# Crossed first blocks for the layer-0 up-projection, and a tile-by-tile interleaved start of crossed streams

A Trainium2 kernel in raw Bass, reviewed for correctness before it was run.

## The reference

~~~python
import math
import jax, jax.numpy as jnp
from jax import lax
import numpy as np
D_MODEL = 2048
BATCH = 1
SEQ = 256
DEPTH = 2
N_MIXERS = 2
N_ATTN_LAYERS = (DEPTH + 1) // 2
N_SSM_LAYERS = DEPTH // 2
N_HEADS = 16
HEAD_DIM = D_MODEL // N_HEADS
DILATED_GROUPS = ((128, 1), (512, 4), (2048, 16))
N_DGROUPS = len(DILATED_GROUPS)
ATTN_BLOCK = 128
QK_COLS = N_DGROUPS * N_HEADS * HEAD_DIM
V_COLS = N_HEADS * HEAD_DIM
ATTN_IN_COLS = 2 * QK_COLS + V_COLS
SSM_GROUP = 16
SSM_NGROUPS = D_MODEL // SSM_GROUP
SSM_STATE = 64
STEP_MIN = 0.001
STEP_MAX = 0.1
D_FF = 5632
CONV_W = 3
EPS = 1e-6
kernel_name = "hybrid_dilated_attn_s5_convffn_adaln"
def rms_norm(x, g):
    xf = x.astype(jnp.float32)
    y = xf * lax.rsqrt(jnp.mean(xf * xf, axis=-1, keepdims=True) + EPS)
    return (y * g.astype(jnp.float32)).astype(x.dtype)
def alibi_slopes():
    return 2.0 ** (-8.0 * jnp.arange(1, N_HEADS + 1, dtype=jnp.float32) / N_HEADS)
def dilated_branch(q, k, v, window, dilation):
    B, T, H, dh = q.shape
    blk = ATTN_BLOCK
    span = window // dilation
    L = -(-T // dilation)
    nb = -(-L // blk)
    Lp = nb * blk
    Tp = Lp * dilation
    def to_classes(a):
        a = jnp.pad(a, ((0, 0), (0, Tp - T), (0, 0), (0, 0)))
        a = a.reshape(B, Lp, dilation, H, dh).transpose(0, 2, 1, 3, 4)
        return a.reshape(B, dilation, nb, blk, H, dh)
    def with_prev(a):
        prev = jnp.pad(a, ((0, 0), (0, 0), (1, 0), (0, 0), (0, 0), (0, 0)))[:, :, :-1]
        return jnp.concatenate([prev, a], axis=3)
    qb = to_classes(q)
    kk = with_prev(to_classes(k))
    vv = with_prev(to_classes(v))
    s = jnp.einsum('brnqhc,brnkhc->brnhqk', qb, kk,
                   preferred_element_type=jnp.float32) * (HEAD_DIM ** -0.5)
    qi = jnp.arange(blk)[:, None]
    kj = jnp.arange(2 * blk)[None, :]
    dist = blk + qi - kj
    nidx = jnp.arange(nb)[:, None, None]
    valid = (dist >= 0) & (dist <= span) & (nidx * blk + kj - blk >= 0)
    bias = -alibi_slopes()[:, None, None] * (dist * dilation).astype(jnp.float32)
    s = jnp.where(valid[:, None], s + bias, -jnp.inf)
    m = jnp.max(s, axis=-1, keepdims=True)
    e = jnp.exp(s - m)
    den = jnp.sum(e, axis=-1, keepdims=True)
    lse = (m + jnp.log(den))[..., 0]
    p = e / den
    o = jnp.einsum('brnhqk,brnkhc->brnqhc', p, vv.astype(jnp.float32))
    o = o.reshape(B, dilation, Lp, H, dh).transpose(0, 2, 1, 3, 4).reshape(B, Tp, H, dh)[:, :T]
    lse = lse.transpose(0, 1, 2, 4, 3).reshape(B, dilation, Lp, H).transpose(0, 2, 1, 3)
    lse = lse.reshape(B, Tp, H)[:, :T]
    return o, lse
def dilated_attention(h, w_in, w_out):
    B, T, _ = h.shape
    proj = h @ w_in
    q, k, v = jnp.split(proj, [QK_COLS, 2 * QK_COLS], axis=-1)
    q = q.reshape(B, T, N_DGROUPS, N_HEADS, HEAD_DIM)
    k = k.reshape(B, T, N_DGROUPS, N_HEADS, HEAD_DIM)
    v = v.reshape(B, T, N_HEADS, HEAD_DIM)
    outs, lses = [], []
    for g, (window, dilation) in enumerate(DILATED_GROUPS):
        o, l = dilated_branch(q[:, :, g], k[:, :, g], v, window, dilation)
        outs.append(o)
        lses.append(l)
    wts = jax.nn.softmax(jnp.stack(lses, axis=0), axis=0)
    o = sum(wts[g][..., None] * outs[g] for g in range(N_DGROUPS))
    return o.reshape(B, T, V_COLS).astype(h.dtype) @ w_out
def _ssm_combine(left, right):
    a1r, a1i, b1r, b1i = left
    a2r, a2i, b2r, b2i = right
    return (a2r * a1r - a2i * a1i,
            a2r * a1i + a2i * a1r,
            a2r * b1r - a2i * b1i + b2r,
            a2r * b1i + a2i * b1r + b2i)
def _s5_core(ug, lb_re, lb_im, bb_re, bb_im, c_re, c_im):
    T = ug.shape[0]
    bu_re = jnp.einsum('tgc,gpc->tgp', ug, bb_re)
    bu_im = jnp.einsum('tgc,gpc->tgp', ug, bb_im)
    ar = jnp.broadcast_to(lb_re, (T,) + lb_re.shape)
    ai = jnp.broadcast_to(lb_im, (T,) + lb_im.shape)
    _, _, xr, xi = lax.associative_scan(_ssm_combine, (ar, ai, bu_re, bu_im), axis=0)
    return jnp.einsum('tgp,gcp->tgc', xr, c_re) - jnp.einsum('tgp,gcp->tgc', xi, c_im)
def s5_mixer(h, w_in, log_step, a_re, a_im, b_re, b_im, c_re, c_im, d_skip, w_gate, w_out):
    B, T, _ = h.shape
    f32 = jnp.float32
    u = (h @ w_in).astype(f32)
    ug = u.reshape(B, T, SSM_NGROUPS, SSM_GROUP)
    step = jnp.exp(log_step.astype(f32))[:, None]
    lr, li = a_re.astype(f32), a_im.astype(f32)
    mag = jnp.exp(lr * step)
    ang = li * step
    lb_re = mag * jnp.cos(ang)
    lb_im = mag * jnp.sin(ang)
    nr, ni = lb_re - 1.0, lb_im
    den = lr * lr + li * li
    coef_re = ((nr * lr + ni * li) / den)[..., None]
    coef_im = ((ni * lr - nr * li) / den)[..., None]
    br, bi = b_re.astype(f32), b_im.astype(f32)
    bb_re = coef_re * br - coef_im * bi
    bb_im = coef_re * bi + coef_im * br
    cr, ci = c_re.astype(f32), c_im.astype(f32)
    y = lax.map(lambda us: _s5_core(us, lb_re, lb_im, bb_re, bb_im, cr, ci), ug)
    y = y.reshape(B, T, D_MODEL) + d_skip.astype(f32) * u
    g = jax.nn.gelu(y).astype(h.dtype)
    g = g * jax.nn.sigmoid(g @ w_gate)
    return g @ w_out
def conv_ffn(h, w_up, conv_w, conv_b, w_down):
    T = h.shape[1]
    a = h @ w_up
    ap = jnp.pad(a, ((0, 0), (CONV_W - 1, 0), (0, 0)))
    a = conv_b + sum(conv_w[j] * ap[:, j:j + T] for j in range(CONV_W))
    gate, up = jnp.split(a, 2, axis=-1)
    return (jax.nn.silu(gate) * up) @ w_down
def setup_inputs(seed: int = 0) -> dict:
    key = jax.random.key(seed)
    ks = iter(jax.random.split(key, 32))
    f32 = jnp.float32
    def nrm(shape, std):
        return std * jax.random.normal(next(ks), shape, f32)
    D, F, G, P, C = D_MODEL, D_FF, SSM_NGROUPS, SSM_STATE, SSM_GROUP
    NA, NB = N_ATTN_LAYERS, N_SSM_LAYERS
    x = nrm((BATCH, SEQ, D), 1.0)
    c = nrm((BATCH, D), 1.0)
    ada_w = nrm((DEPTH, D, 6 * D), 0.3 * D ** -0.5)
    ada_b = nrm((DEPTH, 6 * D), 0.01)
    norm1_g = 1.0 + nrm((DEPTH, D), 0.05)
    norm2_g = 1.0 + nrm((DEPTH, D), 0.05)
    attn_w_in = nrm((NA, D, ATTN_IN_COLS), D ** -0.5)
    attn_w_out = nrm((NA, V_COLS, D), V_COLS ** -0.5)
    ssm_w_in = nrm((NB, D, D), D ** -0.5)
    ssm_log_step = jax.random.uniform(next(ks), (NB, G), f32,
                                      minval=math.log(STEP_MIN), maxval=math.log(STEP_MAX))
    ssm_a_re = -0.5 * jnp.exp(nrm((NB, G, P), 0.05))
    ssm_a_im = jnp.pi * jnp.arange(P, dtype=f32) + nrm((NB, G, P), 0.01)
    ssm_b_re = nrm((NB, G, P, C), (2.0 * C) ** -0.5)
    ssm_b_im = nrm((NB, G, P, C), (2.0 * C) ** -0.5)
    ssm_c_re = nrm((NB, G, C, P), P ** -0.5)
    ssm_c_im = nrm((NB, G, C, P), P ** -0.5)
    ssm_d = nrm((NB, D), 0.5)
    ssm_w_gate = nrm((NB, D, D), D ** -0.5)
    ssm_w_out = nrm((NB, D, D), D ** -0.5)
    ffn_w_up = nrm((DEPTH, D, 2 * F), D ** -0.5)
    ffn_conv_w = nrm((DEPTH, CONV_W, 2 * F), CONV_W ** -0.5)
    ffn_conv_b = nrm((DEPTH, 2 * F), 0.01)
    ffn_w_down = nrm((DEPTH, F, D), F ** -0.5)
    final_norm_g = 1.0 + nrm((D,), 0.05)
    return {"x": x, "c": c, "ada_w": ada_w, "ada_b": ada_b,
            "norm1_g": norm1_g, "norm2_g": norm2_g,
            "attn_w_in": attn_w_in, "attn_w_out": attn_w_out,
            "ssm_w_in": ssm_w_in, "ssm_log_step": ssm_log_step,
            "ssm_a_re": ssm_a_re, "ssm_a_im": ssm_a_im,
            "ssm_b_re": ssm_b_re, "ssm_b_im": ssm_b_im,
            "ssm_c_re": ssm_c_re, "ssm_c_im": ssm_c_im,
            "ssm_d": ssm_d, "ssm_w_gate": ssm_w_gate, "ssm_w_out": ssm_w_out,
            "ffn_w_up": ffn_w_up, "ffn_conv_w": ffn_conv_w, "ffn_conv_b": ffn_conv_b,
            "ffn_w_down": ffn_w_down, "final_norm_g": final_norm_g}
def reference(x, c, ada_w, ada_b, norm1_g, norm2_g, attn_w_in, attn_w_out,
              ssm_w_in, ssm_log_step, ssm_a_re, ssm_a_im, ssm_b_re, ssm_b_im,
              ssm_c_re, ssm_c_im, ssm_d, ssm_w_gate, ssm_w_out,
              ffn_w_up, ffn_conv_w, ffn_conv_b, ffn_w_down, final_norm_g):
    cs = jax.nn.silu(c)
    for i in range(DEPTH):
        j = i // N_MIXERS
        mod = (cs @ ada_w[i] + ada_b[i])[:, None, :]
        sh1, sc1, g1, sh2, sc2, g2 = jnp.split(mod, 6, axis=-1)
        h = rms_norm(x, norm1_g[i]) * (1.0 + sc1) + sh1
        if i % N_MIXERS == 0:
            mix = dilated_attention(h, attn_w_in[j], attn_w_out[j])
        else:
            mix = s5_mixer(h, ssm_w_in[j], ssm_log_step[j], ssm_a_re[j], ssm_a_im[j],
                           ssm_b_re[j], ssm_b_im[j], ssm_c_re[j], ssm_c_im[j],
                           ssm_d[j], ssm_w_gate[j], ssm_w_out[j])
        x = x + g1 * mix
        h = rms_norm(x, norm2_g[i]) * (1.0 + sc2) + sh2
        x = x + g2 * conv_ffn(h, ffn_w_up[i], ffn_conv_w[i], ffn_conv_b[i], ffn_w_down[i])
    return rms_norm(x, final_norm_g)
_drawn_inputs = setup_inputs
def setup_inputs(seed=0):
    import zlib
    import numpy as np
    out = dict(_drawn_inputs(seed))
    spreads = {}
    factors = {'ada_b': 5.044,
     'norm1_g': 8.0,
     'norm2_g': 4.524,
     'ssm_log_step': 64.0,
     'ssm_a_re': 64.0,
     'ssm_a_im': 64.0,
     'ssm_b_re': 64.0,
     'ssm_b_im': 64.0,
     'ssm_c_re': 64.0,
     'ssm_c_im': 64.0,
     'ssm_w_gate': 8.0,
     'ffn_conv_b': 8.0}
    for name, (base, spread) in spreads.items():
        noise = np.random.default_rng([zlib.crc32(name.encode()), seed]).standard_normal(out[name].shape)
        drawn = base * np.exp(spread * noise) if base else spread * noise
        out[name] = __import__('jax').numpy.asarray(drawn.astype(out[name].dtype))
    for name, factor in factors.items():
        out[name] = (out[name] * factor).astype(out[name].dtype)
    return out
~~~

## The kernel before

This version passed the check below.

Parts that the change does not touch are left out, as marked.

~~~python
import functools
import math
from contextlib import ExitStack
import numpy as np
import concourse.bass as bass
from concourse import mybir
F32 = mybir.dt.float32
F32R = mybir.dt.float32r
I32 = mybir.dt.int32
ALU = mybir.AluOpType
ACT = mybir.ActivationFunctionType
AX = mybir.AxisListType
P = 128
D = 2048
T = 256
KT = D // P
HEADS = 16
GROUPS = ((128, 1), (512, 4), (2048, 16))
NG = len(GROUPS)
SCALE = P ** -0.5
F = 5632
FB = F // P
HALF = FB // 2
EPS = 1e-6
SG, SC, SP_ = 128, 16, 64
TILES = SG * SP_ // P
NEG = -1e30
PIECE = 8
HI_FIRST, LO_FIRST = 4, 4
LAG = 4
RAW = 8
S5_RAW = 4
MODW = 1024
FIRST_PARTS = (0, 2, 1, 3)
EARLY, EARLY_STEPS = 9, 21
HELD = ("qkv0", "qkv1")
MODB = MODW // P
ADA = 4
WIDE = {"qkv", "ssm_out", "up1a", "up1a_end", "down1a", "up1b", "up1b_end",
        "down1b"}
CHUNK = 4
NCH = T // CHUNK
class Stream:
    def __init__(self, name, base, blocks_before, slots, uses, count, pieces, ring, tight, ada, sum_due, take_due,
                 crossed):
        self.base, self.block0, self.count, self.pieces = base, blocks_before, count, pieces
# ... lines 47 to 67 left out
def plan():
    streams, uses, base, blocks = {}, [0] * RAW, 0, 0
    last_ring = RAW
    two = [(0, PIECE, False), (PIECE, PIECE, True)]
    down = [(0, 8, False), (8, 7, False), (15, 7, True)]
    def add(name, count, nblocks, parts, ring=RAW, ada=None, sum_due=None, take_due=None,
            crossed=0):
        nonlocal base, blocks, last_ring
        pieces = [(b, *p) for p in parts for b in range(crossed)]
        pieces += [(b, *p) for b in range(crossed, nblocks) for p in parts]
        s = Stream(name, base, blocks, None, uses, count, pieces, ring, min(ring, last_ring), ada, sum_due, take_due,
                   crossed)
        streams[name] = s
        base += count * s.length
        blocks += count * s.blocks
        for j in range(ring):
            uses[j] += count * (s.length // ring)
        last_ring = ring
        return s
    spread = lambda n, steps, s0=0: {s0 + s: [(0, k) for k in range(n) if k * steps // n == s] for s in range(steps)}
    add("qkv0", 1, 28, [(0, PIECE, True)], ring=7)
    add("qkv1", 1, 28, [(PIECE, PIECE, True)], ring=7, sum_due=28 + 10, take_due=28 + 13,
        ada=(4, {10 + 2 * k: [(0, k)] for k in range(8)}))
    add("qkv", 6, 14, two, ring=7, ada=(5, spread(16, 24), {j: [(-1, 8 + j)] if j < 8 else [(0, j - 8)]
                                                           for j in range(24)}))
    add("attn_out", 1, 16, two)
    add("up0a", 3, 12, two, ada=(11, spread(16, 20, 4), spread(16, 17, 7)), sum_due=24, take_due=27)
    add("up0a_end", 1, 8, two, ada=(14, {4 + k: [(0, k)] for k in range(12)}), sum_due=22, take_due=25)
    add("down0a", 1, 16, down, ada=(15, {j: [(-1, 12 + j)] for j in range(4)}))
    add("up0b", 3, 12, two, ada=(15, spread(16, 21), spread(16, 15, 6)))
    add("up0b_end", 1, 8, two, ada=(18, spread(16, 16)), sum_due=20, take_due=23)
    add("down0b", 1, 16, down, ada=(19, spread(16, 34, 6)), sum_due=42, take_due=45)
    add("ssm_in", 1, 16, two, ring=S5_RAW)
    add("gate", 1, 16, two, ring=S5_RAW, ada=(20, spread(16, 21, 8)), crossed=4)
    add("ssm_out", 1, 16, two, ada=(21, spread(16, 28)))
    add("up1a", 1, 20, two, ada=(22, spread(16, 36)))
    add("up1a_end", 1, 24, two, ada=(23, spread(16, 36, 4)), sum_due=44, take_due=47)
    add("down1a", 2, 8, down)
    add("up1b", 5, 8, two)
    add("up1b_end", 1, 4, two)
    add("down1b", 2, 8, down)
    return streams
def run_steps(eng, count, length, step, late, done=0, carry=None, keep=False):
    def body(i, first):
        for j in range(length):
            if not first or j >= done:
                step(i, j)
            if first:
# ... lines 116 to 120 left out
            for f in late.get(j, ()):
                f(i)
    carry = carry or {}
    assert all(due < length for due in carry)
    body(0, True)
# ... lines 126 to 148 left out
def build(nc, a, out):
    st = plan()
    ctx = ExitStack()
    with ctx:
        def sb(name, shape, dt=F32):
            return ctx.enter_context(nc.sbuf_tensor(name, [P, *shape], dt))
        def bank(name, shape):
            return ctx.enter_context(nc.psum_tensor(name, [P, *shape], F32))
        def sem(name):
            return ctx.enter_context(nc.semaphore(name))
        with nc.sbuf_tensor("before", [P, 2 * HALF * T + 2 * KT * T], F32) as before:
# ... lines 160 to 273 left out
        proj = [bank("proj0", [512]), bank("proj1", [512])]
        def home(s, b):
            if b < s.crossed:
                return proj[b // 2][:, b % 2 * T:b % 2 * T + T]
# ... lines 278 to 291 left out
        ef_d = nc.dram_tensor("ef_d", [KT, P, 256], F32, kind="Internal").ap()
        cw_d = nc.dram_tensor("cw_d", [KT, P, 4 * 2 * SC], F32, kind="Internal").ap()
        lam_d = nc.dram_tensor("lam_d", [2, KT, CHUNK * 512], F32, kind="Internal").ap()
        lamr_d = nc.dram_tensor("lamr_d", [KT, 2, SC, CHUNK * 512], F32, kind="Internal").ap()
        tab_d = nc.dram_tensor("tab_d", [KT, P, 512], F32, kind="Internal").ap()
        cp_d = nc.dram_tensor("cp_d", [KT, P, 640], F32, kind="Internal").ap()
        bp_d = nc.dram_tensor("bp_d", [KT, P, 512], F32, kind="Internal").ap()
        u_d = nc.dram_tensor("u_d", [KT, P * T], F32, kind="Internal").ap()
# ... lines 300 to 349 left out
        UPS = {"up0a": 0, "up0a_end": 18, "up0b": 22, "up0b_end": 40,
# ... lines 351 to 381 left out
        def _(sp):
# ... lines 383 to 389 left out
            def first_weights(j):
                s = st["qkv0"]
                sp.wait_ge(ada_summed, 21 + j)
                blk, k0, nk, _ = s.pieces[j]
                sp.dma_start(raw[:, j % s.ring, 0:nk * P], a["w_in"][blk // 7, blk % 7][:, k0 * P:(k0 + nk) * P]).then_inc(
                    raw_in[j % s.ring], 16)
            for n in range(2 * KT):
# ... lines 397 to 403 left out
            for j in range(2):
                for e in early_at(j):
                    early_piece(e)
            def weights(name, src, done=0):
                s = st[name]
                def load(i, j):
# ... lines 410 to 414 left out
                    ahead = s.tight if isinstance(i, int) and i == 0 and j < s.ring else s.ring
                    wait(sp, lo_ready, n - ahead + 1)
                    sp.dma_start(raw[:, j % s.ring, 0:nk * P], src(i, blk)[:, k0 * P:(k0 + nk) * P]).then_inc(
                        raw_in[j % s.ring], 16)
                    if s.ada:
                        part0 = s.ada[0]
                        for late_by, k in s.parts_at(i, j):
# ... lines 422 to 426 left out
                            wait(sp, ada_used, KT * (part - 4) + k - ADA + 1)
                            sp.dma_start(ada[:, k % ADA, :], a["ada_w"][i + part0 + late_by, k]).then_inc(
                                ada_in[k % ADA], 16)
                    if name == "qkv0":
# ... lines 431 to 458 left out
        def _(act):
# ... lines 460 to 463 left out
            for dst, src in ((ident, a["ident"]), (mean_w, a["mean_w"]), (mod_b, a["ada_b"]),
                             (gains, a["gains"]), (slopes, a["slopes"]), (own, a["own"]),
                             (not_first, a["not_first"]), (dskip, a["ssm_d"]), (lane, a["lane"])):
                act.dma_start(dst[:], src).then_inc(consts_in, 16)
            act.dma_start(c_raw, a["ssm_c"]).then_inc(consts_in, 16)
            act.wait_ge(x_in, 16)
# ... lines 470 to 488 left out
            def take_root(number):
                nc.scalar.activation(primer[:], ones[:, 0:1], ACT.Sqrt)
                act.wait_ge(norm_link, 5 * number + 1)
                nc.scalar.activation(root, meansq, ACT.Sqrt).then_inc(root_ready, 1)
            def norm(number, layer, shift, k0=0, nk=KT, root_taken=False, following=None):
                if number and not root_taken:
                    take_root(number)
# ... lines 496 to 501 left out
            def block_ready(s, i, b):
                act.wait_ge(piece_done, s.number(i, s.end_of[b]) + 1)
            act.wait_ge(lam_turned, 1)
            nc.scalar.activation(lam_t, lam_ps, ACT.Copy).then_inc(lam_copied, 1)
# ... lines 506 to 511 left out
            def load_rel(i):
                act.wait_ge(block_out, 28 + 3)
                act.dma_start(rel, a["rel"]).then_inc(rel_in, 16)
            def store_lam(i):
# ... lines 516 to 534 left out
            def evacuate(s, i0, hl, m):
                def f(i):
# ... lines 537 to 544 left out
                    if s.wide:
                        nc.scalar.activation(dst, proj[(7 * hl + m) % 2][:, T:2 * T], ACT.Copy).then_inc(q_tail, 1)
                        return
                    nc.scalar.activation(dst, proj[(7 * hl + m) % 2][:, 0:T], ACT.Copy).then_inc(block_out, 1)
                return f
            def hold(b):
                def f(i):
                    block_ready(st["qkv0"], i, b)
                    nc.scalar.activation(partial[b], proj[b % 2][:, 0:T], ACT.Copy).then_inc(block_out, 1)
                return f
            def exponentials(i0, hl):
# ... lines 556 to 567 left out
            def copy_p(i0, hl):
                def f(i):
                    head = 2 * (i + i0) + hl
                    act.wait_ge(p_turned, head + 1)
                    if not i0 and not hl:
                        act.wait_ge(block_out, 28 + 14)
                    wait(act, pv_done, head)
                    nc.scalar.activation(p_t, pturn[:, 0:3 * P],
# ... lines 576 to 609 left out
            over = heads("qkv", 2, {}, carry, True)
            def plain(name, carry=None, keep=False):
                s = st[name]
                late = {}
                if name == "attn_out":
                    def first_taps(i):
                        act.wait_ge(scores_done, HEADS)
                        act.wait_ge(block_out, st["attn_out"].block0)
                        load_taps(0)
                    def factors(n):
# ... lines 620 to 670 left out
            def up(name, layer, carry):
                s = st[name]
                pair0 = UPS[name]
                f0 = pair0 - 44 * layer
                def tail(pl, side):
                    def f(i):
                        pair = pair0 + i * (s.blocks // 2) + pl
                        block_ready(s, i, 2 * pl + side)
                        wait(act, conv2, 2 * (pair - first_wide_pair) + side - 1)
                        nc.scalar.activation(whole[:, side, :], proj[side][:, T:2 * T], ACT.Copy).then_inc(up_tail, 1)
                    return f
                def tap2(pl, side):
                    def f(i):
                        pair = pair0 + i * (s.blocks // 2) + pl
                        fb = f0 + i * (s.blocks // 2) + pl
                        if s.wide:
                            act.wait_ge(block_out, s.block(i, 2 * pl + side) + 1)
                        else:
                            block_ready(s, i, 2 * pl + side)
                        wait(act, gated_ready, pair - 1)
                        nc.scalar.activation(conv[:, pl % 2, side, :], whole[:, side, :] if s.wide else proj[side][:, 0:T],
                                             ACT.Identity,
                                             bias=tap_b[:, fb, side:side + 1],
                                             scale=taps[:, fb, side, 2:3]).then_inc(conv0, 1)
                        if side == 1:
                            if s.wide:
                                act.wait_ge(conv2, 2 * (pair - first_wide_pair) + 1)
                            else:
                                act.wait_ge(block_out, s.block(i, 2 * pl) + 1)
                            nc.scalar.activation(silu[:, pl % 2, :], conv[:, pl % 2, 0, :], ACT.Silu).then_inc(silu_ready, 1)
                    return f
                def act_high(pl):
                    def f(i):
                        pair = pair0 + i * (s.blocks // 2) + pl
                        dst = pair0 % HALF + i * (s.blocks // 2) + pl
                        act.wait_ge(gated_ready, pair + 1)
                        nc.scalar.activation(a_hi[:, dst, :], gated[:, pl % 2, :], ACT.Copy).then_inc(act_hi, 1)
                    return f
                late = {}
                for pl in range(s.blocks // 2):
                    for side in range(2) if s.wide else ():
                        late.setdefault(4 * pl + 4 + 2 * side, []).append(tail(pl, side))
                    late.setdefault(4 * pl + 4 + s.wide, []).append(tap2(pl, 0))
                    late.setdefault(4 * pl + 6 + s.wide, []).append(tap2(pl, 1))
                    late.setdefault(4 * pl + 9, []).append(act_high(pl))
                return run_steps(act, s.count, s.length, high(s), late,
                                 done=(HI_FIRST + 1) * (name in ("up0a", "up1a")), carry=carry, keep=True)
            def load_taps(layer):
                act.dma_start(taps, a["conv_w"][layer]).then_inc(taps_in, 16)
                act.dma_start(tap_b, a["conv_b"][layer]).then_inc(taps_in, 16)
            def ffn(layer):
                act.wait_ge(taps_in, 32 * (layer + 1))
                carry = {}
                for h in "ab":
                    carry = up(f"up{layer}{h}", layer, carry)
                    carry = up(f"up{layer}{h}_end", layer, carry)
                    carry = plain(f"down{layer}{h}", sooner(carry, 4), keep=(h == "a" or layer == 0))
                return carry
            last = [f for due in sorted(over) for f in over[due]]
            key, head0_weights, value, head0_out, numer, weights_out, head1_out = last
            split_first("up0a", plain("attn_out", {0: [key], 1: [head0_weights], 2: [value, head0_out], 3: [numer],
                                                   4: [weights_out, head1_out]}, keep=True))
            norm(1, 0, 3 * KT, following="up0a")
            for q in range(2):
                act.wait_ge(tab_out[q], 16 * KT // 2)
# ... lines 736 to 750 left out
            act.wait_ge(mod_ready, 20)
            act.wait_ge(lo_ready, st["ssm_in"].base)
            load_bp(0)
            load_cp(0)
# ... lines 755 to 761 left out
            def take_u(n):
                def f(i):
                    block_ready(s5, i, n)
                    wait(act, ypre_done, n - 3)
                    nc.scalar.activation(u[:, n % 4], proj[n % 2][:, 0:T].rearrange("p (a j) -> p j a", j=CHUNK),
                                         ACT.Copy).then_inc(block_out, 1)
                    act.wait_ge(block_out, s5.block(i, n) + 1)
                    act.dma_start(u_d[n].rearrange("(p f) -> p f", p=P), u[:, n % 4].rearrange("p a b -> p (a b)")
                                  ).then_inc(u_out, 16)
# ... lines 771 to 811 left out
            def gate(b):
                def f(i):
                    n = i * s.blocks + b
                    block_ready(s, i, b)
                    wait(act, gm_ready, n - 1)
                    nc.scalar.activation(sig[:, b % 2, :], home(s, b), ACT.Sigmoid).then_inc(block_out, 1)
                return f
            def gate_high(b):
# ... lines 820 to 835 left out
        def _(dve):
            V = nc.vector
            links = [0]
            def link(ins):
                links[0] += 1
                ins.then_inc(prep_link, 1)
                dve.wait_ge(prep_link, links[0])
            def exp_small(dst, src, k, r, q):
                magic = 12582912.0
                link(V.tensor_scalar(r, src, -88.2, 89.0, ALU.max, ALU.min))
# ... lines 846 to 856 left out
            def add_piece(v, slot, k, done):
                c = cs[:, k:k + 1]
                if k == 0:
                    V.tensor_scalar(v, ada[:, slot, :], c, None, ALU.mult).then_inc(ada_used, 1)
                else:
                    dve.wait_ge(ada_used, done)
# ... lines 863 to 897 left out
            def tile_low(number, mod_layer, shift, k):
                dve.wait_ge(norm_hi, KT * number + k + 1)
                V.scalar_tensor_tensor(out=h_lo[:, k, :], in0=hf[:, k % 8, :],
                                       scalar=mod[:, mod_layer, shift + k:shift + k + 1],
                                       in1=h_hi[:, k, :].bitcast(F32), op0=ALU.add, op1=ALU.subtract).then_inc(norm_lo, 1)
            def tiles(number, mod_layer, shift, k0, nk):
                dve.wait_ge(rstd_out, number + 1)
                for k in range(k0, k0 + nk):
# ... lines 906 to 922 left out
            def first_scale(half):
                ks = slice(half * KT // 2, (half + 1) * KT // 2)
                dve.wait_ge(mod_ready, 2 * half + 2)
                V.scalar_tensor_tensor(out=hscale[:, ks], in0=mod[:, 0, KT:2 * KT][:, ks], scalar=1.0,
                                       in1=gains[:, 0, ks], op0=ALU.add, op1=ALU.mult).then_inc(scale_made, 1)
                dve.wait_ge(scale_made, half + 1)
            def take_mod(part, done):
# ... lines 930 to 932 left out
            def low(s):
                def f(i, j):
                    _, _, nk, _ = s.pieces[j]
                    dve.wait_ge(hi_ready, s.number(i, j) + 1)
                    V.tensor_tensor(w_lo[:, j % LAG, 0:nk * P], raw[:, j % s.ring, 0:nk * P],
                                    w_hi[:, j % LAG, 0:nk * P].bitcast(F32), ALU.subtract).then_inc(lo_ready, 1)
                    if s.ada:
                        part = ada_part_done(s.name) + i
                        for late_by, k in s.parts_at(i, j):
                            p = part + late_by
                            if k == 0:
                                if s.name == "qkv1":
                                    dve.wait_ge(prep_done, 1)
                                else:
                                    wait(dve, mod_summed, 0 if s.name == "qkv" and isinstance(i, int) else p - 4)
                                if s.name == "gate":
                                    dve.wait_ge(g_lo, KT)
# ... lines 950 to 968 left out
            R = lambda k: prep[:, k, :]
# ... lines 970 to 1084 left out
            def join(b):
                def f(i):
# ... lines 1087 to 1089 left out
                    else:
                        wait(dve, scores_done, head - 1)
                    dve.wait_ge(block_out, 28 + b)
                    dve.wait_ge(piece_done, 28 + b + 1)
                    V.tensor_tensor(v_t if m == 6 else qk[:, head % 2, m, :], proj[b % 2][:, 0:T], partial[b], ALU.add
                                    ).then_inc(block_out, 1)
                return f
            def gather(s, i0, hl, m):
                def f(i):
                    b = 7 * hl + m
                    dst = v_t if m == 6 else qk[:, hl, m, :]
                    dve.wait_ge(q_tail, 14 * (i + i0 - 2) + b + 1)
                    V.tensor_tensor(dst, proj[b % 2][:, 0:T], dst, ALU.add).then_inc(block_out, 1)
                return f
            def softmax(i0, hl):
# ... lines 1105 to 1205 left out
            def b_powers(n):
# ... lines 1207 to 1217 left out
                return f
            def residual(name, layer, gate, carry=None, keep=False):
                s = st[name]
                late = {}
                ready = 6 if name == "attn_out" else 12 if layer == 0 else 18 if name == "ssm_out" else 24
                def add(b):
                    def f(i):
                        k = i * s.blocks + b
                        if b == 0:
                            dve.wait_ge(mod_ready, ready)
                        dve.wait_ge(piece_done, s.number(i, s.end_of[b]) + 1)
                        g = mod[:, layer, bass.ds(gate + k, 1)]
                        if s.wide:
# ... lines 1231 to 1233 left out
                        V.scalar_tensor_tensor(out=x[:, k, :], in0=proj[b % 2][:, 0:T], scalar=g, in1=x[:, k, :],
                                               op0=ALU.mult, op1=ALU.add).then_inc(block_out, 1)
                        if isinstance(k, int) and k == KT - 1 and name not in ("down0a", "down1a"):
                            dve.wait_ge(block_out, s.block(i, b) + 1)
                            V.tensor_tensor(last_square[:], x[:, k, :], x[:, k, :], ALU.mult).then_inc(last_squared, 1)
                    return f
# ... lines 1240 to 1252 left out
            def up(name, layer, carry):
# ... lines 1254 to 1256 left out
                late = {}
                def join_halves(pl, side):
                    def f(i):
                        pair = pair0 + i * (s.blocks // 2) + pl
                        dve.wait_ge(up_tail, 2 * (pair - first_wide_pair) + side + 1)
                        V.tensor_tensor(whole[:, side, :], proj[side][:, 0:T], whole[:, side, :], ALU.add
                                        ).then_inc(block_out, 1)
                    return f
                def taps10(pl, side):
                    def f(i):
                        pair = pair0 + i * (s.blocks // 2) + pl
                        fb = f0 + i * (s.blocks // 2) + pl
                        cv = conv[:, pl % 2, side, :]
                        def tap(k):
                            return taps[:, fb, side, k:k + 1]
                        dve.wait_ge(conv0, 2 * pair + side + 1)
                        src, made = (whole[:, side], conv2) if s.wide else (proj[side], block_out)
                        V.scalar_tensor_tensor(out=cv[:, 1:T], in0=src[:, 0:T - 1], scalar=tap(1), in1=cv[:, 1:T],
                                               op0=ALU.mult, op1=ALU.add).then_inc(conv1, 1)
                        dve.wait_ge(conv1, 2 * pair + side + 1)
                        V.scalar_tensor_tensor(out=cv[:, 2:T], in0=src[:, 0:T - 2], scalar=tap(0), in1=cv[:, 2:T],
                                               op0=ALU.mult, op1=ALU.add).then_inc(made, 1)
                        if side == 1:
                            if s.wide:
                                dve.wait_ge(conv2, 2 * (pair - first_wide_pair) + 2)
                            else:
                                dve.wait_ge(block_out, s.block(i, 2 * pl + 1) + 1)
                            dve.wait_ge(silu_ready, pair + 1)
                            wait(dve, act_lo, pair - 1)
                            V.tensor_tensor(gated[:, pl % 2, :], silu[:, pl % 2, :], cv, ALU.mult).then_inc(gated_ready, 1)
                    return f
                for pl in range(s.blocks // 2):
                    for side in range(2):
                        if s.wide:
                            late.setdefault(4 * pl + 4 + 2 * side, []).append(join_halves(pl, side))
                        late.setdefault(4 * pl + 4 + 2 * side + s.wide, []).append(taps10(pl, side))
                take_parts(s, late)
                return run_steps(dve, s.count, s.length, low(s), late,
                                 done=LO_FIRST * (name in ("up0a", "up1a")), carry=carry, keep=True)
            def ffn(layer):
                dve.wait_ge(taps_in, 32 * (layer + 1))
                carry = {}
                for h in "ab":
                    carry = up(f"up{layer}{h}", layer, carry)
                    carry = up(f"up{layer}{h}_end", layer, carry)
                    carry = residual(f"down{layer}{h}", layer, 5 * KT, carry, keep=(h == "a" or layer == 0))
                return carry
            last = [f for due in sorted(over) for f in over[due]]
            key, taken, value, head0_low, scores_in, sums_in, head1_low = last
            split_first("up0a", residual("attn_out", 0, 2 * KT, {0: [key], 1: [taken], 2: [value, head0_low, scores_in], 3: [sums_in],
                                                                4: [head1_low]}, keep=True))
            dve.wait_ge(tab_out[0], 16 * KT // 2)
# ... lines 1309 to 1369 left out
            def gate(b):
                def f(i):
                    n = i * s.blocks + b
                    dve.wait_ge(block_out, s.block(i, b) + 1)
                    dve.wait_ge(gf_ready, n + 1)
                    wait(dve, gg_lo, n - 1)
# ... lines 1376 to 1387 left out
        def _(pool):
            G = nc.gpsimd
# ... lines 1390 to 1406 left out
            R = lambda k: prep[:, k, :]
# ... lines 1408 to 1468 left out
            run_steps(pool, s.count, s.length, lambda i, j: None, late)
            def residual(name, norm_number, carry=None, keep=False):
                s = st[name]
                late = {}
                def sq(b):
                    def f(i):
                        k = i * s.blocks + b
                        if isinstance(k, int) and k == KT - 1:
                            return
                        pool.wait_ge(block_out, s.block(i, b) + 1)
                        square_step(k, norm_number)
                    return f
                if norm_number:
                    for b in range(s.blocks):
                        late.setdefault(s.end_of[b] + 4, []).append(sq(b))
                return run_steps(pool, s.count, s.length, lambda i, j: None, late, carry=carry, keep=keep)
            def up(name, carry):
                s = st[name]
                pair0 = UPS[name]
                late = {}
                def low_act(pl):
                    def f(i):
                        pair = pair0 + i * (s.blocks // 2) + pl
                        dst = pair0 % HALF + i * (s.blocks // 2) + pl
                        pool.wait_ge(act_hi, pair + 1)
                        G.tensor_tensor(a_lo[:, dst, :], gated[:, pl % 2, :], a_hi[:, dst, :].bitcast(F32),
                                        ALU.subtract).then_inc(act_lo, 1)
                    return f
                for pl in range(s.blocks // 2):
                    late.setdefault(4 * pl + 9, []).append(low_act(pl))
                return run_steps(pool, s.count, s.length, lambda i, j: None, late, carry=carry, keep=True)
            def ffn(layer, norm_number):
                carry = {}
                for h in "ab":
                    carry = up(f"up{layer}{h}", carry)
                    carry = up(f"up{layer}{h}_end", carry)
                    carry = residual(f"down{layer}{h}", norm_number if h == "b" else 0, carry, keep=(h == "a"))
            residual("attn_out", 1)
            ffn(0, 2)
            s = s5 = st["ssm_in"]
            late = {}
            def magnitudes(n):
                def f(i):
                    wait(pool, scanned, 2 * (n - 1))
                    G.tensor_tensor(magt[:, n % 2], mag[:, 4 * n:4 * n + 4].unsqueeze(2).broadcast_to([P, 4, NCH]),
# ... lines 1514 to 1530 left out
            late = {}
            def whole(b):
                def f(i):
                    n = i * s.blocks + b
# ... lines 1535 to 1540 left out
                    n = i * s.blocks + b
                    pool.wait_ge(gg_hi, n + 1)
                    G.tensor_tensor(h_lo[:, n, :], gmul[:, b % 2, :], h_hi[:, n, :].bitcast(F32),
                                    ALU.subtract).then_inc(gg_lo, 1)
                return f
            for b in range(s.blocks):
                late.setdefault(s.end_of[b] + 3, []).append(whole(b))
                late.setdefault(s.end_of[b] + 6, []).append(gate_low(b))
            carry = run_steps(pool, s.count, s.length, lambda i, j: None, late, carry=sooner(carry, 2), keep=True)
            residual("ssm_out", 3, carry)
            ffn(1, 4)
        @block.tensor
        def _(pe):
            mm = nc.tensor.matmul
            def products(s, hi, lo, ready, cross=False):
                def piece(i, j, signals, cut_at=None, rest=False):
                    b, k0, nk, last = s.pieces[j]
                    n = s.number(i, j)
                    held = s.name in HELD
                    first = isinstance(i, int) and i == 0 and b == 0
                    if k0 == 0 or held:
                        wait(pe, block_out, s.block(i, b) - (1, 2, 2, 3, 2, 1)[min(b, 5) if s.crossed else 0])
                    pe.wait_ge(lo_ready, n + 1)
                    o = home(s, b)
                    carries, rides = b < s.crossed and b % 2 == 0, b < s.crossed and b % 2 == 1
                    both = proj[b % 2][:, :]
                    hl = a_hl if hi is a_hi else h_hl
                    for k in range(cut_at if rest else k0, cut_at if cut_at and not rest else k0 + nk):
                        if first:
                            ready(k + 1)
                        w = slice((k - k0) * P, (k - k0 + 1) * P)
                        end = last and k == k0 + nk - 1
                        if s.wide:
                            if end:
                                mm(o, w_lo[:, j % LAG, w], hi[:, k, :], start=False, stop=False)
                            ins = mm(both, w_hi[:, j % LAG, w], hl[:, k].rearrange("p c t -> p (c t)"), start=(k == 0),
                                     stop=end)
                            if not end:
                                ins = mm(o, w_lo[:, j % LAG, w], hi[:, k, :], start=False, stop=False)
                            continue
                        mm(o, w_hi[:, j % LAG, w], hi[:, k, :], start=(k == (k0 if held else 0) and not rides), stop=False)
                        mm(o, w_hi[:, j % LAG, w], lo[:, k, :], start=False, stop=False)
                        ins = mm(o, w_lo[:, j % LAG, w], hi[:, k, :], start=False, stop=end and not carries)
                    if signals:
                        ins.then_inc(piece_done, signals)
                def f(i, j):
                    if cross == "heads" and isinstance(i, int) and i == 0 and j in (1, 2, 3):
                        if j == 1:
                            piece(i, 2, 0)
                        for n in (1, 3) if j > 1 else ():
                            piece(i, n, 0 if j == 2 else 2 if n == 1 else 1, HEADS - 2, j == 3)
                    elif cross and isinstance(i, int) and i == 0 and j in (1, 2):
                        piece(i, 3 - j, 2 * (j - 1))
                    else:
                        piece(i, j, 1)
                return f
            def sum_part(v, done, *sources):
                for sem_, value in sources:
                    pe.wait_ge(sem_, value)
                wait(pe, mod_ready, done)
                for c in range(MODB):
                    for q in range(4):
                        ins = mm(mod_ps[32 * q:32 * q + 32, c:c + 1], v[:, c * P + 32 * q:c * P + 32 * q + 32], ones[:, 0:1],
                                 start=True, stop=True)
                ins.then_inc(mod_summed, 1)
            def sum_parts(s, late):
                if s.own_part:
                    before = ada_part_done(s.name)
                    def f(i):
                        if s.name.startswith("qkv"):
                            pe.wait_ge(v_ready, turned_for_sum(s.name, i))
                        sum_part(sums_of(s), before + i, (ada_used, KT * (before + i - 4) + KT))
                    late.setdefault(s.sum_due, []).append(f)
            def mean(number):
                if number:
# ... lines 1616 to 1619 left out
                for b in range(2):
                    ins = mm(mean_ps[:, b:b + 1], sumsq[:, b * P:(b + 1) * P], mean_w[:, 0:1], start=True, stop=not number)
                    if number:
                        ins = mm(mean_ps[:, b:b + 1], last_square[:, b * P:(b + 1) * P], mean_w[:, 0:1], start=False,
# ... lines 1624 to 1670 left out
            def scores(i0, hl):
                def f(i):
                    head = 2 * (i + i0) + hl
                    pe.wait_ge(block_out, 7 * head + 35)
                    wait(pe, s_biased, 2 * head)
                    for g in range(NG):
# ... lines 1677 to 1695 left out
            def values(i0, hl):
                def f(i):
# ... lines 1698 to 1701 left out
                    mm(pout[:, 0:T], v_sb[:, 0, :], p_t[:, 0:T], start=True, stop=False)
                    mm(pout[:, P:T], v_sb[:, 1, :], p_t[:, T:T + P], start=False, stop=True).then_inc(pv_done, 1)
                return f
            s = st["qkv0"]
# ... lines 1706 to 1728 left out
            compare()
            def stream(name, hi, lo, ready, cross=False, carry=None, keep=False):
                s = st[name]
                late = {}
# ... lines 1733 to 1771 left out
            def outputs(n):
                def f(i):
                    pe.wait_ge(kd_made, n + 1)
                    pe.wait_ge(cw_made, n + 1)
                    pe.wait_ge(x_made, n + 1)
                    pe.wait_ge(block_out, s5.block(i, n) + 1)
                    wait(pe, ypre_done, n - 1)
                    y = y_ps[n % 2]
# ... lines 1780 to 1800 left out
_OUT = (P, KT, T)
def kernel(**inputs):
# ... lines 1803 to 1808 left out
    L = v["ada_w"].shape[0]
# ... lines 1810 to 1849 left out
    arrays["slopes"] = np.tile(slope.astype(np.float32), (P, 1))
    p = np.arange(P)
    arrays["own"] = (p[:, None] // SC == np.arange(8)[None, :]).astype(np.float32)
    arrays["not_first"] = np.tile((np.arange(NCH) > 0).astype(np.float32), (P, 1))
# ... lines 1854 to 1858 left out
    for name, m in arrays.items():
        maps["in_" + name] = m = np.ascontiguousarray(m)
        aps[name] = nc.dram_tensor("in_" + name, m.shape, F32, kind="ExternalInput").ap()
    out = nc.dram_tensor("out", _OUT, F32, kind="ExternalOutput").ap()
# ... lines 1863 to 1866 left out
~~~

## The change

The first up-projection stream of layer 0 now accumulates four weight blocks together, two per PSUM bank, so the tensor engine has more work for each normalised tile while the norm is still producing tiles. At the start of such a stream, the first two pieces that share a set of activation tiles are issued alternately, one tile at a time. The streams with `cross` set to `True`, which already swapped their first pieces, get the same interleaving. The consumers take each block's address from `home` and their schedule from `end_of`, and VectorE starts on a shared bank only after ScalarE has read both halves.

~~~diff
--- before.py
+++ after.py
@@ -90,9 +90,9 @@
         ada=(4, {10 + 2 * k: [(0, k)] for k in range(8)}))
     add("qkv", 6, 14, two, ring=7, ada=(5, spread(16, 24), {j: [(-1, 8 + j)] if j < 8 else [(0, j - 8)]
                                                            for j in range(24)}))
     add("attn_out", 1, 16, two)
-    add("up0a", 3, 12, two, ada=(11, spread(16, 20, 4), spread(16, 17, 7)), sum_due=24, take_due=27)
+    add("up0a", 3, 12, two, ada=(11, spread(16, 20, 4), spread(16, 17, 7)), sum_due=24, take_due=27, crossed=4)
     add("up0a_end", 1, 8, two, ada=(14, {4 + k: [(0, k)] for k in range(12)}), sum_due=22, take_due=25)
     add("down0a", 1, 16, down, ada=(15, {j: [(-1, 12 + j)] for j in range(4)}))
     add("up0b", 3, 12, two, ada=(15, spread(16, 21), spread(16, 15, 6)))
     add("up0b_end", 1, 8, two, ada=(18, spread(16, 16)), sum_due=20, take_due=23)
@@ -687,9 +687,9 @@
                             act.wait_ge(block_out, s.block(i, 2 * pl + side) + 1)
                         else:
                             block_ready(s, i, 2 * pl + side)
                         wait(act, gated_ready, pair - 1)
-                        nc.scalar.activation(conv[:, pl % 2, side, :], whole[:, side, :] if s.wide else proj[side][:, 0:T],
+                        nc.scalar.activation(conv[:, pl % 2, side, :], whole[:, side, :] if s.wide else home(s, 2 * pl + side),
                                              ACT.Identity,
                                              bias=tap_b[:, fb, side:side + 1],
                                              scale=taps[:, fb, side, 2:3]).then_inc(conv0, 1)
                         if side == 1:
@@ -709,11 +709,11 @@
                 late = {}
                 for pl in range(s.blocks // 2):
                     for side in range(2) if s.wide else ():
                         late.setdefault(4 * pl + 4 + 2 * side, []).append(tail(pl, side))
-                    late.setdefault(4 * pl + 4 + s.wide, []).append(tap2(pl, 0))
-                    late.setdefault(4 * pl + 6 + s.wide, []).append(tap2(pl, 1))
-                    late.setdefault(4 * pl + 9, []).append(act_high(pl))
+                    late.setdefault(s.end_of[2 * pl] + 3 + s.wide, []).append(tap2(pl, 0))
+                    late.setdefault(s.end_of[2 * pl + 1] + 3 + s.wide, []).append(tap2(pl, 1))
+                    late.setdefault(s.end_of[2 * pl + 1] + 6, []).append(act_high(pl))
                 return run_steps(act, s.count, s.length, high(s), late,
                                  done=(HI_FIRST + 1) * (name in ("up0a", "up1a")), carry=carry, keep=True)
             def load_taps(layer):
                 act.dma_start(taps, a["conv_w"][layer]).then_inc(taps_in, 16)
@@ -1268,10 +1268,10 @@
                         fb = f0 + i * (s.blocks // 2) + pl
                         cv = conv[:, pl % 2, side, :]
                         def tap(k):
                             return taps[:, fb, side, k:k + 1]
-                        dve.wait_ge(conv0, 2 * pair + side + 1)
-                        src, made = (whole[:, side], conv2) if s.wide else (proj[side], block_out)
+                        dve.wait_ge(conv0, 2 * pair + (2 if 2 * pl < s.crossed else side + 1))
+                        src, made = (whole[:, side], conv2) if s.wide else (home(s, 2 * pl + side), block_out)
                         V.scalar_tensor_tensor(out=cv[:, 1:T], in0=src[:, 0:T - 1], scalar=tap(1), in1=cv[:, 1:T],
                                                op0=ALU.mult, op1=ALU.add).then_inc(conv1, 1)
                         dve.wait_ge(conv1, 2 * pair + side + 1)
                         V.scalar_tensor_tensor(out=cv[:, 2:T], in0=src[:, 0:T - 2], scalar=tap(0), in1=cv[:, 2:T],
@@ -1288,9 +1288,9 @@
                 for pl in range(s.blocks // 2):
                     for side in range(2):
                         if s.wide:
                             late.setdefault(4 * pl + 4 + 2 * side, []).append(join_halves(pl, side))
-                        late.setdefault(4 * pl + 4 + 2 * side + s.wide, []).append(taps10(pl, side))
+                        late.setdefault(s.end_of[2 * pl + side] + 3 + s.wide, []).append(taps10(pl, side))
                 take_parts(s, late)
                 return run_steps(dve, s.count, s.length, low(s), late,
                                  done=LO_FIRST * (name in ("up0a", "up1a")), carry=carry, keep=True)
             def ffn(layer):
@@ -1494,9 +1494,9 @@
                         G.tensor_tensor(a_lo[:, dst, :], gated[:, pl % 2, :], a_hi[:, dst, :].bitcast(F32),
                                         ALU.subtract).then_inc(act_lo, 1)
                     return f
                 for pl in range(s.blocks // 2):
-                    late.setdefault(4 * pl + 9, []).append(low_act(pl))
+                    late.setdefault(s.end_of[2 * pl + 1] + 6, []).append(low_act(pl))
                 return run_steps(pool, s.count, s.length, lambda i, j: None, late, carry=carry, keep=True)
             def ffn(layer, norm_number):
                 carry = {}
                 for h in "ab":
@@ -1552,21 +1552,24 @@
         @block.tensor
         def _(pe):
             mm = nc.tensor.matmul
             def products(s, hi, lo, ready, cross=False):
-                def piece(i, j, signals, cut_at=None, rest=False):
+                def piece(i, j, signals, cut_at=None, rest=False, only=None):
                     b, k0, nk, last = s.pieces[j]
                     n = s.number(i, j)
                     held = s.name in HELD
                     first = isinstance(i, int) and i == 0 and b == 0
-                    if k0 == 0 or held:
+                    opening = only is None or only == k0
+                    if (k0 == 0 or held) and opening:
                         wait(pe, block_out, s.block(i, b) - (1, 2, 2, 3, 2, 1)[min(b, 5) if s.crossed else 0])
-                    pe.wait_ge(lo_ready, n + 1)
+                    if opening:
+                        pe.wait_ge(lo_ready, n + 1)
                     o = home(s, b)
                     carries, rides = b < s.crossed and b % 2 == 0, b < s.crossed and b % 2 == 1
                     both = proj[b % 2][:, :]
                     hl = a_hl if hi is a_hi else h_hl
-                    for k in range(cut_at if rest else k0, cut_at if cut_at and not rest else k0 + nk):
+                    ks = range(cut_at if rest else k0, cut_at if cut_at and not rest else k0 + nk)
+                    for k in ks if only is None else (only,):
                         if first:
                             ready(k + 1)
                         w = slice((k - k0) * P, (k - k0 + 1) * P)
                         end = last and k == k0 + nk - 1
@@ -1588,10 +1591,15 @@
                         if j == 1:
                             piece(i, 2, 0)
                         for n in (1, 3) if j > 1 else ():
                             piece(i, n, 0 if j == 2 else 2 if n == 1 else 1, HEADS - 2, j == 3)
-                    elif cross and isinstance(i, int) and i == 0 and j in (1, 2):
-                        piece(i, 3 - j, 2 * (j - 1))
+                    elif (cross is True or s.crossed) and isinstance(i, int) and i == 0 and j < (2 if s.crossed else 3):
+                        other = 1 if s.crossed else 2
+                        for k in range(PIECE) if j == 0 else ():
+                            piece(i, 0, k == PIECE - 1, only=k)
+                            piece(i, other, s.crossed and k == PIECE - 1, only=k)
+                        if j == 2:
+                            piece(i, 1, 2)
                     else:
                         piece(i, j, 1)
                 return f
             def sum_part(v, done, *sources):
~~~

## The check

The check is the build for the chip, then a run in the instruction-level simulator with its race detector on. The run must end, and the outputs must be finite and agree with the reference within bounds. The ways it can end:

A. it passes
B. a data race: two accesses to the same memory (SBUF, PSUM or DRAM) that nothing orders, a PSUM bank conflict among them
C. a semaphore race: a wait that different increments can meet, or an increment or clear that is not ordered with a wait and can change what the wait sees
D. deadlock or hang: instructions wait on each other for ever, whether the build finds the cycle, the simulator stops, or the run times out
E. NaN or inf turns up in an output or on the way
F. wrong values: finite, but they differ from the reference by more than the check allows
G. a read of memory that was never written or still holds another tile's data, or an access out of bounds
H. the build refuses the kernel: no space, an operand or instruction that the hardware rules do not allow, or a check of the builder such as low-precision accumulation
I. the chip stops the program with an error

## The review, before the run

**PSUM banks (first risk).** With `crossed=4`, blocks 0 and 1 share `proj0`, and blocks 2 and 3 share `proj1`.
- Block 0 issues `start` at k=0, which clears the written bits of the whole bank. Block 1 `rides` without `start`, and the interleave issues block 0's k=0 first, so block 1 overwrites cleanly.
- ScalarE reads both halves in `tap2(pl,0)` and `tap2(pl,1)`. VectorE waits for `conv0` at `2 * pair + 2` on crossed pairs, so the two engines never read one bank together.
- Refill uses offsets (1,2,2,3,2,1). Block 4 waits for block0+2, so both users of bank 0 are out. Block 5 waits for block0+4. Blocks 2 and 3 wait for block0. In trips 1 and 2, block 0 waits until the previous trip's block 10 is out. All of these hold.
- ScalarE must not read block 0 while PE still writes block 1 in the same bank. That depends on `end_of` for paired blocks, whose definition is left out. `gate` uses the same `home`, `block_ready` and `carries` scheme and passed, so the definition presumably covers the pair.

**`piece_done` counts.**
- Crossed: pieces 0 and 1 each signal once at k=7, j=1 issues nothing, and the total is 2.
- Uncrossed with `cross is True`: piece 0 signals 1, piece 2 signals 0 and piece 1 signals 2, so the total is 3 as before. A count of 1 still means slot 0 of `w_hi` and `w_lo` is free.
- `cross="heads"` at j=0 falls through to the ordinary `piece`, because the test is `cross is True`.
- The signal may be a Python `True`, which should act as 1.

**Schedules.** For uncrossed "two" streams, `end_of[2*pl]+3` is 4pl+4, and `end_of[2*pl+1]` plus 3 or 6 is 4pl+6 or 4pl+9, all unchanged. If paired ends are 5 and 7, ScalarE runs pair 0 at step 8, pair 1 at step 10, and `act_high` at 11 and 13.
- At step 8, `tap2(0,1)` increments `conv0` before it waits on `block_out` for the silu. VectorE's `taps10(0,0)` needs only `conv0`, so there is no cycle.
- PE piece 8 needs VectorE step 8, which needs only pieces up to 5.
- PE piece 10 needs VectorE step 10, which needs only pieces up to 7.
- The `conv`, `silu` and `gated` double buffers keep their `gated_ready` and `act_lo` waits. Six pairs per trip keeps the parity.

**Start of up0a and up1a.** The interleave needs `lo_ready` for piece 1 (or piece 2) before k=1. `LO_FIRST` is 4, and both streams start with those pieces already split. ScalarE's fifth split waits on piece 0, which still needs only tiles 0 to 7. `first` calls `ready(k+1)` before block 0's tile, and the other block then uses that same tile.

**Least trusted: `gate`.** It is also crossed, so it now takes the interleaved branch, and no pre-split is visible for it. At step 0, PE needs `lo_ready` of piece 1 before its own step-0 carried work from `ssm_in`.
- VectorE reaches `low(1)` only after its carried step-0 work. If that work waits on PE work carried at the same step, such as `outputs(n)`, the kernel hangs.
- The visible pairs put VectorE's consumer three steps after PE's producer (24/27, 22/25, 42/45).
- Piece 0 already waited for `block_out` at block0-1, which is `take_u(14)`. If that is due at end+3, it is ScalarE's carried step 0, so the ScalarE leg was already independent of PE's step-0 carry.
- The VectorE leg rests on lines not shown.

**Operands and numerics.** `home` returns a 256-column slice, so `src[:, 0:T-1]` stays inside the block. VectorE has one PSUM input. Each block keeps its summation order. Weight loads follow `s.pieces`, so the new order reaches the DMAs.

Chances: A 76%, B 6%, C 1%, D 11%, E 0.5%, F 2.5%, G 1%, H 1.5%, I 0.5%.

Forecast: A.

## The result

The version passed the check.

## An earlier try

An earlier version of this change failed with a data race:

~~~text
PsumBankConflict: PSUM bank conflict (core 0): DVE READ(proj0) and the earlier Activation READ(proj0) both use PSUM bank 0, partitions 0-31, and nothing orders them: the earlier instruction is Activation instruction #568 and engine DVE is only synchronized with Activation instructions through #567. Two engines may not access one 2048-byte PSUM bank within the same 32-partition quadrant at the same time, reads included and whether or not their bytes overlap (here partitions 0-127 on Activation and 0-127 on DVE): the bank is one single-ported RAM per partition and the hardware does not arbitrate. On trn2 the NEFF runs to completion and NRT reports TRAINIUM_NC_ERROR_TYPE_PSUM_COLLISION (NRT_EXEC_COMPLETED_WITH_ERR, code 1004), a colliding read can return corrupted data and a colliding Activation or DVE write is mostly dropped; measured for every pairing of a PE write, an Activation read or write and a DVE read or write in one block, clean across quadrants and across banks. Order the two with a semaphore wait, or put them on different banks. (neuron-cc's scheduler fences such pairs, in a pass concourse does not run; Tile serializes the accesses to each PSUM bank.)
[cut]
~~~

From that version to this one:

~~~diff
--- before.py
+++ after.py
@@ -1263,19 +1263,19 @@
                                         ).then_inc(block_out, 1)
                     return f
                 def taps10(pl, side):
                     def f(i):
                         pair = pair0 + i * (s.blocks // 2) + pl
                         fb = f0 + i * (s.blocks // 2) + pl
                         cv = conv[:, pl % 2, side, :]
                         def tap(k):
                             return taps[:, fb, side, k:k + 1]
-                        dve.wait_ge(conv0, 2 * pair + side + 1)
+                        dve.wait_ge(conv0, 2 * pair + (2 if 2 * pl < s.crossed else side + 1))
                         src, made = (whole[:, side], conv2) if s.wide else (home(s, 2 * pl + side), block_out)
                         V.scalar_tensor_tensor(out=cv[:, 1:T], in0=src[:, 0:T - 1], scalar=tap(1), in1=cv[:, 1:T],
                                                op0=ALU.mult, op1=ALU.add).then_inc(conv1, 1)
                         dve.wait_ge(conv1, 2 * pair + side + 1)
                         V.scalar_tensor_tensor(out=cv[:, 2:T], in0=src[:, 0:T - 2], scalar=tap(0), in1=cv[:, 2:T],
                                                op0=ALU.mult, op1=ALU.add).then_inc(made, 1)
                         if side == 1:
                             if s.wide:
                                 dve.wait_ge(conv2, 2 * (pair - first_wide_pair) + 2)
~~~

## Which parts matter

Each of these was run through the same check:

- the change without its part at lines 94 to 94 (from `add("up0a", 3, 12, two, ada=(11, spread(16, 20, 4), spread(16, 17, 7))`) of the kernel before: passed the check
- the change without its part at lines 1272 to 1292 (from `dve.wait_ge(conv0, 2 * pair + side + 1)`) of the kernel before: deadlocked ("DeadlockException: Deadlock detected! / simulate(): machine quiescent with 54 timeline(s) still parked — deadlock: /   core 0 I-14822: parked on SemWait { wait: SyncWait { sync_type: semaphore, id: 188, ant_name: Some("act_hi"), wait_mode: sem_ge_imm, wait_value: Some(1), wait_reg: None }, receive_overhead_ns: 35 }")

## Why

**Two engines on one PSUM bank.** With `crossed=4` and `home`, blocks 0 and 1 are the two halves of `proj0`, and blocks 2 and 3 are the two halves of `proj1`. ScalarE reads both halves in `tap2(pl, 0)` and `tap2(pl, 1)`, and VectorE reads them again in `taps10`.

The order comes from `dve.wait_ge(conv0, 2 * pair + (2 if 2 * pl < s.crossed else side + 1))`. Each pair adds two to `conv0`, so on a crossed pair even side 0 waits until both ScalarE reads are done.

The earlier try decides this. It differed only in that line, which read `2 * pair + side + 1`. For pair 0, side 0 that is a wait for 1, which the first ScalarE read alone satisfies, while the second read of the same bank may still be running. The tool reported "DVE READ(proj0) and the earlier Activation READ(proj0)" with nothing ordering them. Uncrossed pairs keep one block per bank, so `side + 1` is enough there.

**VectorE's place in the stream.** For a crossed stream, `pieces` lists the first part of blocks 0 to 3, then their second parts. Blocks 0 and 1 therefore end at pieces 4 and 5. `taps10` is now due at `s.end_of[2 * pl + side] + 3 + s.wide`. The run without lines 1272 to 1292 kept the old step, `4 * pl + 4`, and deadlocked.

In code order, `run_steps` does `low` for step j and then the late work of step j. At the old place, VectorE meets `taps10(0, 0)` after `low` of piece 4 and before `low` of piece 5.
- VectorE waits there for `conv0`, which ScalarE raises in `tap2(0, 0)`.
- ScalarE waits in `block_ready` for the last piece of the pair, taking `end_of` as 5 for both blocks.
- PE cannot run piece 5 until `lo_ready` counts it, and that `low` stands behind VectorE's wait.

The reported wait, `act_hi` at 1, fits GpSimd in `low_act` for pair 0. It is downstream of this cycle: `act_high` needs `gated_ready`, which VectorE never raises.

The definition of `end_of` is left out, so the cycle is an inference that fits the message. That run also dropped the `conv0` wait and the `home` operand. The old wait used in its place was weaker, so it cannot itself have made the deadlock.

**Written bits.** In the interleave, `piece(i, 0, k == PIECE - 1, only=k)` comes before the other block's tile. Block 0's `start` at k=0 therefore clears the bank first, and block 1, which `rides`, overwrites and then adds. The Trainium skill page "PSUM — Partial Sum Buffer" says such a start clears the bits of the whole bank in the quadrants written. In the opposite order block 1's first products would be lost at its next tile (not run).

**Refilling the banks.** The offsets `(1, 2, 2, 3, 2, 1)` make block 4 wait until two blocks of the trip are out, and block 5 until four are. Each bank is thus drained of both users first.

**Counts at the start.** On a crossed stream, pieces 0 and 1 each signal once at their last tile and step 1 issues nothing. On an uncrossed one the signals are 1, then 2 at step 2. `opening` keeps each piece's `lo_ready` wait at its first tile.

**The part left out at line 94.** Without `crossed=4` on `up0a` the version still passed. The new interleave therefore passes the check for `gate`, which is crossed, and for the uncrossed streams that take it. The `end_of` schedules also hold where no block is crossed.

Not settled: how much slack the schedule has, and whether any other step would also pass.

## On a chip

The simulator pass says nothing of whether the interleaved start makes the kernel faster; no timing is shown. The ordering matters on the chip too: the Trainium skill page "PSUM — Partial Sum Buffer" states that hardware does not arbitrate a bank collision and that even two reads on different engines can return wrong data, so the `conv0` wait has to hold there under any timing.

## The review in hindsight

The forecast was right, and the deciding step was "VectorE waits for `conv0` at `2 * pair + 2` on crossed pairs, so the two engines never read one bank together." The earlier try, which lacked exactly that wait, failed with that bank conflict.

The schedule section also held up. It took paired ends of 5 and 7 and checked that VectorE's late work needs only pieces that are already split. The run without lines 1272 to 1292, which hold VectorE's step, deadlocked.

The step trusted least was `gate` ("Least trusted: `gate`"), whose surroundings are largely left out. That was a fair place to doubt. The run without `crossed=4` on `up0a` passed with `gate` in the interleaved branch, so the start of `gate` did not hang in the simulator.

## What to carry to other kernels

When two accumulators are moved into one PSUM bank, recount every wait that was sized for one block per bank: a reader on a second engine must be ordered against every access the first engine makes to the bank within the same 32-partition quadrant, not only its read of the same block. When blocks finish later because their pieces are reordered, move every consumer's step with them. An in-order engine that both prepares the next piece and consumes the finished block deadlocks if the consumer stands before the preparation it depends on.
